# A change to a kernel

A Trainium2 kernel in Tile. Each change is traced through the code before it is run; then its result is given, and at the end why.

## The inputs

From the reference program:

~~~python
D_MODEL = 1024
BATCH = 1
SEQ = 256
DEPTH = 1
CONV_CH = 512
CONV_KERNEL = 31
ATTN_HEADS = 4
ATTN_HEAD_DIM = 64
ATTN_V_DIM = 2 * ATTN_HEAD_DIM
ATTN_WIDTH = ATTN_HEADS * ATTN_V_DIM
MIX_WIDTH = CONV_CH + ATTN_WIDTH
IN_COLS = 2 * CONV_CH + 3 * ATTN_WIDTH
N_EXPERTS = 32
TOP_K = 4
D_FF = D_MODEL
SWIGLU_LIMIT = 7.0
SWIGLU_ALPHA = 1.702
Q_BLOCK = 128
ROW_BLOCK = 256
N_MOD = 6
EPS = 1e-5
kernel_name = "hymba_conformer_diffattn_moe_adaln"
_drawn_inputs = setup_inputs
def setup_inputs(seed: int = 0) -> dict:
    key = jax.random.key(seed)
    ks = jax.random.split(key, 24)
    L, D, E = DEPTH, D_MODEL, N_EXPERTS
    n = lambda k, shape, s: jax.random.normal(k, shape, jnp.float32) * s
    return {
        "x": n(ks[0], (BATCH, SEQ, D), 1.0),
        "c": n(ks[1], (BATCH, D), 1.0),
        "w_ada": n(ks[2], (L, D, N_MOD * D), 0.5 * D ** -0.5),
        "b_ada": n(ks[3], (L, N_MOD * D), 0.02),
        "norm1_g": 1.0 + n(ks[4], (L, D), 0.02),
        "w_in": n(ks[5], (L, D, IN_COLS), D ** -0.5),
        "q_norm_g": 1.0 + n(ks[6], (L, ATTN_HEAD_DIM), 0.02),
        "k_norm_g": 1.0 + n(ks[7], (L, ATTN_HEAD_DIM), 0.02),
        "lambda_q1": n(ks[8], (L, ATTN_HEAD_DIM), 0.1),
        "lambda_k1": n(ks[9], (L, ATTN_HEAD_DIM), 0.1),
        "lambda_q2": n(ks[10], (L, ATTN_HEAD_DIM), 0.1),
        "lambda_k2": n(ks[11], (L, ATTN_HEAD_DIM), 0.1),
        "subln_g": 1.0 + n(ks[12], (L, ATTN_V_DIM), 0.02),
        "conv_w": n(ks[13], (L, CONV_KERNEL, CONV_CH), CONV_KERNEL ** -0.5),
        "conv_b": n(ks[14], (L, CONV_CH), 0.02),
        "conv_ln_g": 1.0 + n(ks[15], (L, CONV_CH), 0.02),
        "conv_ln_b": n(ks[16], (L, CONV_CH), 0.02),
        "w_out": n(ks[17], (L, MIX_WIDTH, D), MIX_WIDTH ** -0.5),
        "norm2_g": 1.0 + n(ks[18], (L, D), 0.02),
        "w_router": n(ks[19], (L, D, E), D ** -0.5),
        "b_router": n(ks[20], (L, E), 0.01),
        "w_gate_up": n(ks[21], (L, E, D, 2 * D_FF), D ** -0.5),
        "b_gate_up": n(ks[22], (L, E, 2 * D_FF), 0.02),
        "w_down": n(ks[23], (L, E, D_FF, D), D_FF ** -0.5),
        "b_down": n(jax.random.fold_in(key, 99), (L, E, D), 0.02),
    }
def setup_inputs(seed=0):
    import zlib
    import numpy as np
    out = dict(_drawn_inputs(seed))
    spreads = {}
    factors = {'norm1_g': 6.111,
     'q_norm_g': 8.0,
     'k_norm_g': 8.0,
     'lambda_q1': 3.524,
     'lambda_k1': 8.0,
     'lambda_q2': 8.0,
     'subln_g': 7.83,
     'conv_b': 8.0,
     'conv_ln_g': 8.0,
     'conv_ln_b': 8.0,
     'norm2_g': 3.878,
     'b_router': 4.593,
     'b_gate_up': 8.0,
     'b_down': 8.0}
    for name, (base, spread) in spreads.items():
        noise = np.random.default_rng([zlib.crc32(name.encode()), seed]).standard_normal(out[name].shape)
        drawn = base * np.exp(spread * noise) if base else spread * noise
        out[name] = __import__('jax').numpy.asarray(drawn.astype(out[name].dtype))
    for name, factor in factors.items():
        out[name] = (out[name] * factor).astype(out[name].dtype)
    return out
~~~

## The kernel

This version passes the check below.

~~~python
import concourse.bass as bass
import concourse.tile as tile
from concourse import mybir
F32 = mybir.dt.float32
BF = mybir.dt.bfloat16
I32 = mybir.dt.int32
AF = mybir.ActivationFunctionType
OP = mybir.AluOpType
AX = mybir.AxisListType
ET = mybir.EngineType
PSUM = bass.MemoryType.PSUM
T = 256
NT = 2
KD = 8
NE = 32
EPS = 1e-5
LAM0 = 0.2
SLOPES = [2.0 ** (-2 * (h + 1)) for h in range(4)]
PC = {}
_n = 0
for _name, _w in (("c", 8), ("n1", 8), ("n2", 8), ("bada", 48), ("cw", 124), ("cb", 4), ("lg", 4), ("lb", 4),
                  ("qg", 1), ("kg", 1), ("sg", 1), ("lam", 256), ("br", 32), ("wr", 256)):
    PC[_name] = (_n, _n + _w)
    _n += _w
NPAR = _n
def hybrid_layer(tc, xT_d, par_d, ada_d, win_d, wout_d, bgu_d, bdn_d, wgu_d, wdn_d, out_d):
    nc = tc.nc
    V, A, G, TE = nc.vector, nc.scalar, nc.gpsimd, nc.tensor
    opened = []
    def pool(**kw):
        p = tc.tile_pool(reuse_waits="tile", **kw)
        r = p.__enter__()
        opened.append((r, p))
        return r
    def close(r):
        i = [j for j, (a, _) in enumerate(opened) if a is r][0]
        opened.pop(i)[1].__exit__(None, None, None)
    cp = pool(name="keep", bufs=1, side="left")
    ringA = pool(name="ringA", bufs=8, side="left")
    ringW = pool(name="ringW", bufs=4, side="left")
    mid = pool(name="mid", bufs=1, side="left")
    early = pool(name="early", bufs=1, side="right")
    par = mid.tile([128, NPAR], F32, name="par")
    nc.sync.dma_start(par, par_d)
    xT = cp.tile([128, KD, T], F32, name="xT")
    for i in range(2):
        nc.sync.dma_start(xT[:, 4 * i:4 * i + 4], xT_d[:, 4 * i:4 * i + 4])
    def pc(name, i=None, j=None):
        a, b = PC[name]
        if i is None:
            return par[:, a:b]
        return par[:, a + i:a + (i + 1 if j is None else j)]
    def chunk(src, pl=ringA):
        t = pl.tile([128, 2048], F32, name="w")
        nc.sync.dma_start(t, src)
        return t
    ADA, WI, WO = {}, {}, {}
    def load_ada(s, q):
        ADA[s, q] = chunk(ada_d[s, q])
    pad = early.tile([128, 4, T + 31], F32, name="pad")
    acc = early.tile([128, 4, T], F32, name="acc")
    mean512 = early.tile([128, 128], F32, name="mean512")
    lp = early.tile([128, 2, 64], F32, name="lp")
    sq1 = early.tile([128, KD, T], F32, name="hT")
    qT = early.tile([128, 4, T], F32, name="qT")
    kT = early.tile([128, 4, T], F32, name="kT")
    alibi = early.tile([128, 4, NT, T], BF, name="alibi")
    bgu = early.tile([NE, 2048], F32, name="s8")
    vt = early.tile([128, NT, 512], F32, name="vt")
    b3m = early.tile([NE, 2048], BF, name="osb")
    dist = early.tile([128, NT, T], F32, name="sqq")
    for q in range(4):
        load_ada(1, q)
        load_ada(0, q)
        WI[0, q] = chunk(win_d[q])
    for c in range(2):
        WI[1, c] = chunk(win_d[4 + c])
    load_ada(4, 0)
    load_ada(4, 1)
    nc.sync.dma_start(bgu, bgu_d)
    for c in range(2):
        WI[2, c] = chunk(win_d[6 + c])
    load_ada(4, 2)
    load_ada(4, 3)
    for c in range(2):
        WI[3, c] = chunk(win_d[8 + c])
    fold_w = [ringW.tile([128, 2048], F32, name="w") for i in range(2)]
    for s in (3, 2):
        for q in range(4):
            load_ada(s, q)
    WO[0] = [chunk(wout_d[0, c], ringW) for c in range(2)]
    dgrid = mid.tile([128, 128], I32, name="dgrid")
    G.iota(dgrid, pattern=[[1, 128]], base=0, channel_multiplier=-1)
    iota = cp.tile([128, T], F32, name="iota")
    G.iota(iota, pattern=[[1, T]], base=1, channel_multiplier=0, allow_small_or_imprecise_dtypes=True)
    G.iota(dist, pattern=[[-128, NT], [1, T]], base=0, channel_multiplier=-1,
           allow_small_or_imprecise_dtypes=True)
    def rms_scale(ss, n, width, tag, between=lambda: None):
        m, r, t, u = [(cp if tag == "2" and i == 1 else mid).tile([128, width], I32 if i == 2 else F32, name=x + tag)
                      for i, x in enumerate(("rm", "rr", "rsi", "rsu"))]
        V.tensor_scalar(m, ss, 1.0 / n, EPS, op0=OP.mult, op1=OP.add)
        between()
        V.tensor_scalar(t, m.bitcast(I32), -0.5, 1597463007.0, op0=OP.mult, op1=OP.add)
        y = t.bitcast(F32)
        for i in range(3):
            V.tensor_tensor(u, y, y, OP.mult)
            between()
            V.scalar_tensor_tensor(u, u, -0.5, m, op0=OP.mult, op1=OP.mult)
            between()
            V.scalar_tensor_tensor(r if i == 2 else y, u, 1.5, y, op0=OP.add, op1=OP.mult)
            between()
        return r
    order = tc.manual_schedule(engines={ET.PE, ET.DVE, ET.Activation, ET.SP, ET.Pool})
    order.__enter__()
    zero = mid.tile([128, 512], BF, name="zero")
    V.memset(zero, 0.0)
    identf = cp.tile([128, 128], F32, name="identf")
    V.tensor_scalar(identf, dgrid, 0.0, None, op0=OP.is_equal)
    V.memset(mean512, 1.0 / 512)
    V.memset(pad[:, :, 0:15], 0.0)
    V.memset(pad[:, :, 15 + T:], 0.0)
    fold = mid.tile([128, 32], F32, name="fold")
    V.tensor_add(fold, identf[:, 0:32], identf[:, 32:64])
    V.tensor_add(fold, fold, identf[:, 64:96])
    V.tensor_add(fold, fold, identf[:, 96:128])
    cwp = mid.tile([128, 4, 32], F32, name="cwp")
    V.memset(cwp[:, :, 31:], 0.0)
    quad = mid.tile([128, 1], F32, name="quad")
    V.memset(quad, 0.0)
    for i in range(4):
        V.memset(quad[32 * i:32 * i + 1], 1.0)
    ps_c = pool(name="ps_c", bufs=1, space=PSUM, side="right")
    pcr = [ps_c.tile([128, 512], F32, name=f"cr{i}") for i in range(2)]
    for i in range(8):
        TE.matmul(pcr[i % 2], zero[:, 0:128], zero, start=True, stop=True)
    cs = mid.tile([128, KD], F32, name="cs")
    A.activation(cs, pc("c"), AF.Sigmoid)
    V.tensor_mul(cs, cs, pc("c"))
    V.tensor_copy(cwp[:, :, 0:31], pc("cw").rearrange("p (j i) -> p j i", i=31))
    crow = cp.tile([128, 1024], F32, name="crow")
    for h in range(2):
        for k in range(4):
            TE.transpose(pcr[h][:, k * 128:k * 128 + 128], cs[:, 4 * h + k:4 * h + k + 1].to_broadcast([128, 128]),
                         identf)
    for h in range(2):
        A.activation(crow[:, 512 * h:512 * h + 512], pcr[h], AF.Copy)
    modT = cp.tile([128, 6, KD], F32, name="modT")
    pcw = ps_c.tile([128, 4, 32], F32, name="ss")
    cwq = cwp.rearrange("p j (g s) -> p (j g) s", s=4)
    for b in range(4):
        for i in range(4):
            TE.matmul(pcw[32 * i:32 * i + 32, b], identf[:, 32 * b:32 * b + 32], cwq[:, :, i], start=True, stop=True)
    cwr = mid.tile([128, 4, 4, 8], F32, name="cwr")
    A.activation(cwr.rearrange("p b j g -> p b (j g)"), pcw, AF.Copy)
    def make_folds(i):
        V.tensor_tensor(fold_w[i].rearrange("p (n b c) -> p n b c", b=4, c=32),
                        fold[:, None, None, :].to_broadcast([128, 16, 4, 32]),
                        cwr[:, :, 2 * i:2 * i + 2].rearrange("p b j g -> p (j g) b")[:, :, :, None]
                        .to_broadcast([128, 16, 4, 32]), OP.mult)
    make_folds(1)
    def mod(s, q, halves=(0, 1)):
        for i in halves:
            w = ADA[s, q][:, i * 1024:i * 1024 + 1024]
            V.scalar_tensor_tensor(w, w, 1.0, crow, op0=OP.mult, op1=OP.mult,
                                   accum_out=modT[:, s, 2 * q + i:2 * q + i + 1])
        if 1 not in halves:
            return
        m = modT[:, s, 2 * q:2 * q + 2]
        V.tensor_add(m, m, pc("bada", 8 * s + 2 * q, 8 * s + 2 * q + 2))
    for q in range(4):
        part = slice(2 * q, 2 * q + 2)
        A.activation(sq1[:, part], xT[:, part], AF.Square)
    ssr = ps_c.tile([128, T], F32, name="ss")
    for k in range(KD):
        g = k % 4 * 32
        TE.matmul(ssr[g:g + 32], mean512[:, 0:32], sq1[:, k], start=k < 4, stop=k > 3)
    ssrow = mid.tile([128, T], F32, name="ssrow")
    A.activation(ssrow, ssr, AF.Copy)
    ss1 = ps_c.tile([128, NT], F32, name="ss")
    for t in range(NT):
        TE.matmul(ss1[:, t:t + 1], ssrow[:, t * 128:t * 128 + 128], quad, start=True, stop=True)
    a1 = mid.tile([128, KD], F32, name="a1")
    def scale1(q):
        ks = slice(2 * q, 2 * q + 2)
        V.scalar_tensor_tensor(a1[:, ks], modT[:, 1, ks], 1.0, pc("n1", 2 * q, 2 * q + 2), op0=OP.add, op1=OP.mult)
    r1 = rms_scale(ss1, 2, NT, "1")
    mod(1, 0)
    scale1(0)
    mod(0, 0)
    rb = ps_c.tile([128, T], F32, name="rb")
    for t in range(NT):
        TE.transpose(rb[:, t * 128:t * 128 + 128], r1[:, t:t + 1].to_broadcast([128, 128]), identf)
    hT = early.tile([128, KD, T], F32, name="hT")
    def norm_x(q):
        ks = slice(2 * q, 2 * q + 2)
        V.tensor_mul(hT[:, ks], xT[:, ks], rb[:, None, :].to_broadcast([128, 2, T]))
    def make_h(q):
        for k in range(2 * q, 2 * q + 2):
            if k % 2:
                A.activation(hT[:, k], hT[:, k], AF.Identity, scale=a1[:, k:k + 1], bias=modT[:, 0, k:k + 1])
            else:
                V.tensor_scalar(hT[:, k], hT[:, k], a1[:, k:k + 1], modT[:, 0, k:k + 1],
                                op0=OP.mult, op1=OP.add)
    pcv = [ps_c.tile([128, 2, T], F32, name=f"cv{j}") for j in range(4)]
    def conv_in(q, j):
        for g in range(2):
            for kk in range(2):
                k = 2 * q + kk
                o = kk * 1024 + g * 512 + j * 128
                TE.matmul(pcv[j][:, g], WI[0, q][:, o:o + 128], hT[:, k], start=k == 0 and g == 0,
                          stop=k == KD - 1, skip_group_check=True)
    JS = (2, 3, 1, 0)
    XS = {}
    def spread(j):
        XS[j] = early.tile([128, 4, T + 28], F32, name="xs", bufs=2)
        for b in range(4):
            px = ps_s.tile([128, T + 28], F32, name="pt", bufs=2)
            for i in range(4):
                TE.matmul(px[32 * i:32 * i + 32], identf[:, 32 * b:32 * b + 32],
                          pad[:, j, i:i + T + 28], start=True, stop=True)
            A.activation(XS[j][:, b], px, AF.Copy)
    def conv(j):
        pcn = ps_s.tile([128, T], F32, name="pc")
        for g in range(8):
            for b in range(4):
                o = (j % 2 * 8 + g) * 128 + b * 32
                TE.matmul(pcn[32 * b:32 * b + 32], fold_w[j // 2][:, o:o + 32], XS[j][:, b, 4 * g:4 * g + T],
                          start=g == 0, stop=g == 7)
        A.activation(acc[:, j], pcn, AF.Identity, bias=pc("cb", j))
    tiny = mid.tile([128, 1], F32, name="tiny")
    def table(f):
        A.activation(tiny, identf[:, 0:1], f)
    b3 = cp.tile([96, 2048], BF, name="b3")
    identb = mid.tile([128, 128], BF, name="identb")
    before = mid.tile([128, 128], BF, name="before")
    onesb = mid.tile([128, 128], BF, name="onesb")
    ehot = cp.tile([96, NE], BF, name="ehot")
    eh = early.tile([96, 3, NE], F32, name="eh")
    lam = mid.tile([128, 2], F32, name="lam")
    gq8 = mid.tile([128, 1], F32, name="gq8")
    sg8 = mid.tile([128, 1], F32, name="sg8")
    for q in range(4):
        if q:
            mod(1, q)
            scale1(q)
            mod(0, q)
        norm_x(q)
        make_h(q)
        if q == 0:
            A.activation(dist, dist, AF.Abs)
        elif q == 1:
            for h in range(2):
                A.activation(alibi[:, h], dist, AF.Copy, scale=-SLOPES[h])
        elif q == 2:
            for h in range(2, 4):
                A.activation(alibi[:, h], dist, AF.Copy, scale=-SLOPES[h])
        else:
            table(AF.Sigmoid)
        for j in JS:
            conv_in(q, j)
            if q == 3:
                sg = early.tile([128, T], F32, name="qn", bufs=2)
                A.activation(sg, pcv[j][:, 1], AF.Sigmoid)
                V.tensor_mul(pad[:, j, 15:15 + T], pcv[j][:, 0], sg)
                if j == JS[1]:
                    make_folds(0)
    close(ps_c)
    ps_s = pool(name="ps_s", bufs=1, space=PSUM, side="right")
    mixT = mid.tile([128, KD, T], F32, name="mixT")
    pall = early.tile([128, 8, T], F32, name="s8")
    osb = early.tile([128, 8, 128], F32, name="osb")
    PQ, SQ = {}, {}
    def proj(w, t):
        PQ[w, t] = ps_s.tile([128, 512], F32, name="pq", bufs=4)
        for k in range(KD):
            TE.matmul(PQ[w, t], hT[:, k, t * 128:t * 128 + 128],
                      WI[1 + w, k // 4][:, (k % 4) * 512:(k % 4) * 512 + 512], start=k == 0, stop=k == KD - 1)
    def head_squares(w, t):
        if t == 0:
            SQ[w] = mid.tile([128, NT, 8], F32, name=f"sq{w}")
        sq = early.tile([128, 512], F32, name="sqq")
        A.activation(sq, PQ[w, t], AF.Square)
        V.tensor_reduce(SQ[w][:, t], sq.rearrange("p (g i) -> p g i", i=64), axis=AX.X, op=OP.add)
    def head_norm(w):
        r = rms_scale(SQ[w].rearrange("p a b -> p (a b)"), 64, 16, f"q{w}")
        for t in range(NT):
            qn = early.tile([128, 8, 64], F32, name="qn", bufs=2)
            V.tensor_mul(qn, PQ[w, t].rearrange("p (g i) -> p g i", i=64),
                         r[:, 8 * t:8 * t + 8, None].to_broadcast([128, 8, 64]))
            PQ[w, t] = qn
    def head_turn(w, t):
        qn = PQ[w, t]
        tp = ps_s.tile([128, 4, 128], F32, name="pt", bufs=2)
        for h in range(4):
            TE.transpose(tp[:, h], qn[:, 2 * h:2 * h + 2].rearrange("p a b -> p (a b)"), identf)
        ts = slice(t * 128, t * 128 + 128)
        A.activation((qT, kT)[w][:, :, ts], tp, AF.Copy, scale=(gq8, pc("kg"))[w])
    SC, SM = {}, {}
    def scores(h):
        SC[h] = sp = [ps_s.tile([128, NT, T], F32, name="pq", bufs=4) for c in range(2)]
        for t in range(NT):
            for c in range(2):
                cs_ = slice(64 * c, 64 * c + 64)
                TE.matmul(sp[c][:, t], qT[cs_, h, t * 128:t * 128 + 128], kT[cs_, h], start=t == 0, stop=False,
                          skip_group_check=True)
        for c in range(2):
            TE.matmul(sp[c], identb, alibi[:, h], start=False, stop=True, skip_group_check=True)
    def softmax(h):
        sp = SC.pop(h)
        nm = early.tile([128, 2, NT], F32, name="nm", bufs=2)
        for c in range(2):
            V.tensor_reduce(nm[:, c], sp[c], axis=AX.X, op=OP.max, negate=True)
        p1 = early.tile([128, NT, T], F32, name="p1", bufs=2)
        sm = early.tile([128, 2, NT], F32, name="smx", bufs=2)
        for c in range(2):
            for t in range(NT):
                A.activation(p1[:, t] if c else pall[:, 2 * h + t], sp[c][:, t], AF.Exp, bias=nm[:, c, t:t + 1],
                             accum_out=sm[:, c, t:t + 1])
        SM[h] = p1, sm
    def difference(h):
        p1, sm = SM.pop(h)
        V.reciprocal(sm, sm)
        V.tensor_mul(sm[:, 1], sm[:, 1], nlam.to_broadcast([128, NT]))
        for t in range(NT):
            p0 = pall[:, 2 * h + t]
            V.tensor_scalar(p0, p0, sm[:, 0, t:t + 1], None, op0=OP.mult)
            V.scalar_tensor_tensor(p0, p1[:, t], sm[:, 1, t:t + 1], p0, op0=OP.mult, op1=OP.add)
    PO = {}
    def turn_p(h):
        for u in (2 * h, 2 * h + 1):
            pt = ps_s.tile([128, NT, 128], F32, name="pt", bufs=2)
            for kt in range(NT):
                TE.transpose(pt[:, kt], pall[:, u, kt * 128:kt * 128 + 128], identf)
            A.activation(pall[:, u], pt.rearrange("p a b -> p (a b)"), AF.Copy)
    def attend(u):
        h = u // 2
        if u % 4 == 0:
            PO[u // 4] = ps_s.tile([128, 4, 128], F32, name="po")
        po = PO[u // 4][:, u % 4]
        for kt in range(NT):
            TE.matmul(po, pall[:, u, kt * 128:kt * 128 + 128], vt[:, kt, h * 128:h * 128 + 128], start=kt == 0, stop=kt == NT - 1)
    def head_out(i, **kw):
        sq = early.tile([128, 4, 128], F32, name="sqq")
        A.activation(sq, PO[i], AF.Square)
        ss = mid.tile([128, 4], F32, name="sso", bufs=2)
        V.tensor_reduce(ss, sq, axis=AX.X, op=OP.add)
        ro = rms_scale(ss, 128, 4, f"o{i}", **kw)
        V.tensor_mul(osb[:, 4 * i:4 * i + 4], PO[i], ro[:, :, None].to_broadcast([128, 4, 128]))
    def head_mix(h):
        pt = ps_s.tile([128, NT, 128], F32, name="pt", bufs=2)
        for t in range(NT):
            TE.transpose(pt[:, t], osb[:, 2 * h + t], identf)
        A.activation(mixT[:, 4 + h], pt.rearrange("p a b -> p (a b)"), AF.Copy, scale=sg8)
    proj(0, 0)
    spread(2)
    head_squares(0, 0)
    mod(4, 0)
    V.tensor_scalar(identb, dgrid, 0.0, None, op0=OP.is_equal)
    V.tensor_scalar(before, dgrid, 0.0, None, op0=OP.is_gt)
    V.memset(onesb, 1.0)
    V.tensor_scalar(gq8, pc("qg"), 0.125, None, op0=OP.mult)
    V.tensor_scalar(sg8, pc("sg"), 1.0 - LAM0, None, op0=OP.mult)
    proj(0, 1)
    conv(2)
    spread(3)
    A.activation(b3[0:32], bgu, AF.Copy)
    mod(4, 1)
    head_squares(0, 1)
    head_norm(0)
    proj(1, 0)
    conv(3)
    spread(1)
    V.tensor_sub(bgu, bgu, b3[0:32])
    A.activation(b3m, bgu, AF.Copy)
    for t in range(NT):
        head_turn(0, t)
    mod(4, 2)
    head_squares(1, 0)
    V.tensor_sub(bgu, bgu, b3m)
    A.activation(b3[32:64], b3m, AF.Copy)
    A.activation(b3[64:96], bgu, AF.Copy)
    proj(1, 1)
    spread(0)
    mod(4, 3)
    for i in range(2):
        V.tensor_mul(lp[:, i], pc("lam", 128 * i, 128 * i + 64), pc("lam", 128 * i + 64, 128 * i + 128))
    V.tensor_reduce(lam, lp, axis=AX.X, op=OP.add)
    head_squares(1, 1)
    head_norm(1)
    A.activation(lam, lam, AF.Exp)
    nlam = mid.tile([128, 1], F32, name="nlam")
    V.tensor_sub(nlam, lam[:, 1:2], lam[:, 0:1])
    V.tensor_scalar(nlam, nlam, -LAM0, None, op0=OP.add)
    proj(2, 0)
    for t in range(NT):
        head_turn(1, t)
    scores(0)
    A.activation(vt[:, 0], PQ[2, 0], AF.Copy)
    mod(3, 0)
    proj(2, 1)
    softmax(0)
    A.activation(vt[:, 1], PQ[2, 1], AF.Copy)
    scores(1)
    mod(3, 1, (0,))
    difference(0)
    conv(1)
    softmax(1)
    turn_p(0)
    scores(2)
    mod(3, 1, (1,))
    difference(1)
    conv(0)
    WO[1] = [chunk(wout_d[1, c], ringW) for c in range(2)]
    for q in range(4):
        load_ada(5, q)
    mu = ps_s.tile([128, T], F32, name="pc")
    for j in JS:
        TE.matmul(mu, mean512, acc[:, j], start=j == JS[0], stop=j == JS[-1])
    softmax(2)
    turn_p(1)
    for u in range(4):
        attend(u)
    scores(3)
    V.tensor_sub(acc, acc, mu[:, None, :].to_broadcast([128, 4, T]))
    sqc = early.tile([128, 4, T + 31], F32, name="pad")
    A.activation(sqc[:, :, :T], acc, AF.Square)
    difference(2)
    softmax(3)
    vsr = ps_s.tile([128, T], F32, name="pc")
    for j in range(4):
        TE.matmul(vsr[32 * j:32 * j + 32], mean512[:, 0:32], sqc[:, j, :T], start=True, stop=True)
    vrow = mid.tile([128, T], F32, name="ssrow")
    A.activation(vrow, vsr, AF.Copy)
    vs = ps_s.tile([128, 2], F32, name="pc")
    for t in range(NT):
        TE.matmul(vs[:, t:t + 1], vrow[:, t * 128:t * 128 + 128], quad, start=True, stop=True)
    turn_p(2)
    rv = rms_scale(vs, 1, NT, "c")
    rbc = ps_s.tile([128, T], F32, name="pc")
    for t in range(NT):
        TE.transpose(rbc[:, t * 128:t * 128 + 128], rv[:, t:t + 1].to_broadcast([128, 128]), identf)
    difference(3)
    table(AF.Sigmoid)
    for j in range(4):
        V.tensor_mul(acc[:, j], acc[:, j], rbc)
        A.activation(sqc[:, j, :T], acc[:, j], AF.Sigmoid, scale=pc("lg", j), bias=pc("lb", j))
        V.tensor_scalar(acc[:, j], acc[:, j], pc("lg", j), pc("lb", j), op0=OP.mult, op1=OP.add)
    for j in range(4):
        V.tensor_mul(mixT[:, j], acc[:, j], sqc[:, j, :T])
    head_out(0)
    turn_p(3)
    for u in range(4, 8):
        attend(u)
    po4 = [ps_s.tile([128, 2, T], F32, name="pq", bufs=4) for i in range(4)]
    def out_proj(d, i, ks, first=False, last=False):
        for k in ks:
            o = (k % 2) * 1024 + d * 128
            TE.matmul(po4[d // 2][:, d % 2], WO[i][k // 2][:, o:o + 128], mixT[:, 4 * i + k],
                      start=first and k == 0 and d % 2 == 0, stop=last and k == 3, skip_group_check=True)
    a2 = cp.tile([128, KD], F32, name="a2")
    for d in range(2):
        out_proj(d, 0, range(4), True)
    head_out(1)
    for h in range(2):
        head_mix(h)
    mod(3, 2)
    for d in range(2, 6):
        out_proj(d, 0, range(4), True)
    V.scalar_tensor_tensor(a2, modT[:, 4], 1.0, pc("n2"), op0=OP.add, op1=OP.mult)
    wr = mid.tile([128, KD, NE], F32, name="wr")
    V.tensor_mul(wr, pc("wr").rearrange("p (k e) -> p k e", e=NE), a2[:, :, None].to_broadcast([128, KD, NE]))
    mod(3, 3)
    for h in (2, 3):
        head_mix(h)
    for d in (6, 7):
        out_proj(d, 0, range(4), True)
    sh2 = modT[:, 3]
    rbias = mid.tile([128, NE], F32, name="rbias")
    sb = ps_s.tile([128, NE], F32, name="pc")
    for k in range(KD):
        TE.matmul(sb, sh2[:, k:k + 1].to_broadcast([128, 128]), pc("wr", 32 * k, 32 * k + 32),
                  start=k == 0, stop=k == KD - 1)
    mod(2, 0)
    mod(2, 1)
    V.tensor_add(rbias, sb, pc("br"))
    for i in range(3):
        V.tensor_scalar(eh[:, i], dgrid[:96, :NE], -32.0 * i, None, op0=OP.is_equal)
    V.tensor_add(eh[:, 0], eh[:, 0], eh[:, 1])
    V.tensor_add(ehot, eh[:, 0], eh[:, 2])
    close(early)
    ringB = pool(name="ringB", bufs=7, side="right")
    late = pool(name="late", bufs=1, side="right")
    pattern = [ringA] * 8 + [ringB] * 7 + [ringW] * 4
    counter = [0]
    def wtile():
        pl = pattern[(counter[0]) % len(pattern)]
        counter[0] += 1
        return pl.tile([128, 2048], F32, name="w")
    def wchunk(src):
        t = wtile()
        nc.sync.dma_start(t, src)
        return t
    x2 = xT
    xtok = cp.tile([128, NT, 1024], F32, name="xtok")
    ss2 = ps_s.tile([128, 2], F32, name="po")
    pl = ps_s.tile([128, NT, NE], F32, name="pc")
    S2 = {}
    s2all = late.tile([128, T], F32, name="s2all")
    ones1 = late.tile([128, 1], F32, name="ones1")
    G.memset(ones1, 1.0)
    def residual(d):
        V.scalar_tensor_tensor(x2[:, d], po4[d // 2][:, d % 2], modT[:, 2, d:d + 1], xT[:, d],
                               op0=OP.mult, op1=OP.add)
        if d:
            S2[d] = late.tile([128, T], F32, name="s2", bufs=2)
        A.activation(S2[d] if d else s2all, x2[:, d], AF.Square)
    def add_squares(d):
        V.tensor_add(s2all, s2all, S2[d])
    def route(d):
        for t in range(NT):
            ts = slice(t * 128, t * 128 + 128)
            TE.matmul(pl[:, t], x2[:, d, ts], wr[:, d], start=d == 0 and t == 0, stop=d == KD - 1,
                      skip_group_check=True)
    def squares(s2, first):
        for t in range(NT):
            TE.matmul(ss2[:, t:t + 1], s2[:, t * 128:t * 128 + 128], ones1, start=first and t == 0, stop=not first,
                      skip_group_check=True)
    def turn_x(t, q):
        px = ps_s.tile([128, 4, 128], F32, name="pt", bufs=2)
        for i in range(4):
            TE.transpose(px[:, i], x2[:, 4 * q + i, t * 128:t * 128 + 128], identf)
        A.activation(xtok[:, t, q * 512:q * 512 + 512], px.rearrange("p a b -> p (a b)"), AF.Copy)
    MODS = {0: (2, 2), 1: (2, 3), 3: (5, 0), 4: (5, 1), 6: (5, 2), 5: (5, 3)}
    before_d = None
    for d in (0, 1, 2, 3, 4, 6, 5, 7):
        out_proj(d, 1, range(4), last=True)
        residual(d)
        if d in MODS:
            mod(*MODS[d])
        if before_d is not None:
            route(before_d)
            if before_d:
                add_squares(before_d)
        before_d = d
        if d in (6, 7):
            turn_x(d - 6, 0)
    squares(s2all, True)
    route(KD - 1)
    squares(S2[7], False)
    for t in range(NT):
        turn_x(t, 1)
    warm = ps_s.tile([128, 512], F32, name="pt", bufs=2)
    for i in range(8):
        TE.matmul(warm, zero[:, 0:128], zero, start=True, stop=True)
    r2 = rms_scale(ss2, 1024, NT, "2")
    L = cp.tile([128, NT, NE], F32, name="L")
    m8 = cp.tile([128, NT, 8], F32, name="m8")
    mk = cp.tile([128, NT, NE], F32, name="mk")
    eq = mid.tile([128, NT, NE], F32, name="eq")
    need = mid.tile([128, NT], F32, name="need")
    cum = mid.tile([128, NT, NE], F32, name="cum")
    ge = cp.tile([128, NT, NE], F32, name="ge")
    nmx = cp.tile([128, NT], F32, name="nmx")
    gs = cp.tile([128, NT], F32, name="gs")
    mkb = mid.tile([128, NT, NE], BF, name="mkb")
    for t in range(NT):
        V.scalar_tensor_tensor(L[:, t], pl[:, t], r2[:, t:t + 1], rbias, op0=OP.mult, op1=OP.add)
    for t in range(NT):
        V.max(m8[:, t], L[:, t])
    fourth = m8[:, :, 3:4].to_broadcast([128, NT, NE])
    V.tensor_tensor(eq, L, fourth, OP.is_equal)
    V.tensor_tensor(mk, L, fourth, OP.is_gt)
    V.tensor_reduce(need, mk, axis=AX.X, op=OP.add, negate=True)
    for t in range(NT):
        V.tensor_tensor_scan(cum[:, t], eq[:, t], eq[:, t], 0.0, op0=OP.add, op1=OP.max)
    V.tensor_scalar(need, need, 4.0, None, op0=OP.add)
    for t in range(NT):
        V.scalar_tensor_tensor(eq[:, t], cum[:, t], need[:, t:t + 1], eq[:, t], op0=OP.is_le, op1=OP.mult)
    V.tensor_add(mkb, mk, eq)
    pp = ps_s.tile([128, 3, NE], F32, name="pt", bufs=2)
    TE.matmul(pp[:, 0], before, mkb[:, 0], start=True, stop=True)
    TE.matmul(pp[:, 1], onesb, mkb[:, 0], start=True, stop=False)
    TE.matmul(pp[:, 1], before, mkb[:, 1], start=False, stop=True)
    TE.matmul(pp[:, 2], onesb, mkb[:, 0], start=True, stop=False)
    TE.matmul(pp[:, 2], onesb, mkb[:, 1], start=False, stop=True)
    warm = ps_s.tile([128, 512], F32, name="pt", bufs=2)
    for i in range(6):
        TE.matmul(warm, zero[:, 0:128], zero, start=True, stop=True)
    V.tensor_add(mk, mk, eq)
    pos = cp.tile([128, NT, NE], F32, name="pos")
    V.scalar_tensor_tensor(pos, pp[:, 0:2], 1.0, mk, op0=OP.add, op1=OP.mult)
    counts = cp.tile([1, NE + 2], F32, name="counts")
    V.tensor_copy(counts[:, :NE], pp[0:1, 2])
    cnt = cp.tile([1, NE + 2], I32, name="cnt")
    XG, S, O, PP = {}, {}, {}, {}
    def affine(dst, src, k):
        if k % 2:
            A.activation(dst, src, AF.Identity, scale=a2[:, k:k + 1], bias=sh2[:, k:k + 1])
        else:
            V.tensor_scalar(dst, src, a2[:, k:k + 1], sh2[:, k:k + 1], op0=OP.mult, op1=OP.add)
    def hots(es, name, weight):
        hot = wk.tile([128, NT, 2, 64], F32, name=name)
        for t in range(NT):
            for i, e in enumerate(es):
                V.tensor_scalar(hot[:, t, i], iota[:, 0:64], pos[:, t, e:e + 1], weight(t, e),
                                op0=OP.is_equal, op1=OP.mult)
        return hot.rearrange("p a b c -> p a (b c)")
    def gate_hots(es):
        return hots(es, "hotg", lambda t, e: ge[:, t, e:e + 1])
    def prep_hot(p):
        PP[p] = hots((2 * p, 2 * p + 1), "hot", lambda t, e: r2[:, t:t + 1])
        XG[p] = wk.tile([128, KD, 128], F32, name="xg", bufs=2)
    def gather(p, q, tag="misc"):
        px = ps_e.tile([128, 4, 128], F32, name=tag)
        for i in range(4):
            k = 4 * q + i
            for t in range(NT):
                TE.matmul(px[:, i], xtok[:, t, k * 128:k * 128 + 128], PP[p][:, t], start=t == 0, stop=t == NT - 1)
        return px
    def gathered(p, q, px):
        for i in range(4):
            affine(XG[p][:, 4 * q + i], px[:, i], 4 * q + i)
    def prep_s(p, hot, tag="pg"):
        px = ps_e.tile([128, NT, 128], F32, name=tag)
        for t in range(NT):
            TE.transpose(px[:, t], hot[:, t], identf)
        S[p] = wk.tile([128, NT, 128], F32, name="s", bufs=2)
        A.activation(S[p], px, AF.Copy)
    def scatter(p):
        for d in range(KD):
            TE.matmul(Y[d // 2][:, d % 2], O[p][:, d * 128:d * 128 + 128], S[p].rearrange("p a b -> p (a b)"),
                      start=False, stop=False, skip_group_check=True)
    def scatter_one(d):
        TE.matmul(Y[d // 2][:, d % 2], O[NE // 2 - 1][0:64, d * 128:d * 128 + 128],
                  S[NE // 2 - 1].rearrange("p a b -> p (a b)")[0:64], start=False, stop=False, skip_group_check=True)
    def bias(e, g, tag=None):
        P = ps_e.tile([128, 512], F32, name=tag or ("pg", "pu")[g])
        for n in range(2):
            o = g * 1024 + n * 512
            TE.matmul(P[64 * n:64 * n + 64], ehot[:, e:e + 1].to_broadcast([96, 64]), b3[:, o:o + 512],
                      start=True, stop=False)
        return P
    def gate_up(P, xg, W, between=None):
        for k in range(KD):
            if between:
                between(k)
            for n in range(2):
                o = (k % 2) * 1024 + n * 512
                TE.matmul(P[64 * n:64 * n + 64], xg[:, k], W[k // 2][:, o:o + 512], start=False, stop=k == KD - 1)
        return P
    def act_g(P, sg=None):
        gp = wk.tile([128, 512], F32, name="gp")
        V.tensor_scalar(gp, P, 7.0, None, op0=OP.min)
        if sg is None:
            sg = wk.tile([128, 512], F32, name="sg")
        A.activation(sg, gp, AF.Sigmoid, scale=1.702)
        V.tensor_mul(sg, gp, sg)
        return sg
    def act_u(P, sg, out=None):
        y = wk.tile([128, 512], F32, name="gp")
        V.tensor_scalar(y, P, -7.0, 7.0, op0=OP.max, op1=OP.min)
        out = y if out is None else out
        V.scalar_tensor_tensor(out, y, 1.0, sg, op0=OP.add, op1=OP.mult)
        return out
    def turn(y, yT=None):
        px = ps_e.tile([128, 4, 128], F32, name="pu")
        for j in range(4):
            TE.transpose(px[:, j], y[:, j * 128:j * 128 + 128], identf)
        if yT is None:
            yT = wk.tile([128, 4, 128], F32, name="yT")
        A.activation(yT[:, 0:2], px[:, 0:2], AF.Copy)
        V.tensor_copy(yT[:, 2:4], px[:, 2:4])
        return yT
    def down_part(W, f, n):
        if W is LAST:
            return W[2 * n + f // 4][:, (f % 4) * 512:(f % 4) * 512 + 512]
        o = (f % 2) * 1024 + n * 512
        return W[f // 2][:, o:o + 512]
    def down(yT, W):
        P = ps_e.tile([128, 512], F32, name="pd")
        for f in range(8):
            for n in range(2):
                half, j = divmod(f, 4)
                TE.matmul(P[64 * n:64 * n + 64], yT[:, j, half * 64:half * 64 + 64], down_part(W, f, n),
                          start=f == 0, stop=f == 7)
        return P
    def extra_hot(e, b):
        hot = wk.tile([128, NT, 64], F32, name="hx")
        for t in range(NT):
            V.tensor_scalar(hot[:, t], iota[:, 64 * b:64 * b + 64], pos[:, t, e:e + 1], r2[:, t:t + 1],
                            op0=OP.is_equal, op1=OP.mult)
        return hot
    def extra_gate(e, b, W, hot):
        xg = more2.rearrange("p (k s) -> p k s", k=KD)
        for q, tag in enumerate(("misc", "pd")):
            px = ps_e.tile([128, 4, 64], F32, name=tag)
            for i in range(4):
                k = 4 * q + i
                for t in range(NT):
                    TE.matmul(px[:, i], xtok[:, t, k * 128:k * 128 + 128], hot[:, t], start=t == 0, stop=t == NT - 1)
            for i in range(4):
                affine(xg[:, 4 * q + i], px[:, i], 4 * q + i)
        hg = more1.rearrange("p (t c s) -> p t c s", t=NT, c=2)
        for t in range(NT):
            V.tensor_scalar(hg[:, t], iota[:, None, 64 * b:64 * b + 64].to_broadcast([128, 2, 64]),
                            pos[:, t, e:e + 1], ge[:, t, e:e + 1], op0=OP.is_equal, op1=OP.mult)
        act_g(gate_up(bias(e, 0), xg, W), more3)
        px = ps_e.tile([128, NT, 128], F32, name="misc")
        for t in range(NT):
            TE.transpose(px[:, t], more1[:, t * 128:t * 128 + 128], identf)
        A.activation(more1.rearrange("p (a b) -> p a b", a=NT), px, AF.Copy)
    def extra_up(e, W):
        xg = more2.rearrange("p (k s) -> p k s", k=KD)
        act_u(gate_up(bias(e, 1, "pg"), xg, W), more3, more3)
    def extra_down(W):
        P = down(turn(more3, more2.rearrange("p (a b) -> p a b", a=4)), W)
        V.tensor_copy(more2[0:64], P[0:64])
        A.activation(more2[64:128], P[64:128], AF.Copy)
        for d in range(KD):
            hs = slice(d // 4 * 64, d // 4 * 64 + 64)
            TE.matmul(Y[d // 2][:, d % 2], more2[hs, (d % 4) * 128:(d % 4) * 128 + 128], more1[hs],
                      start=False, stop=False, skip_group_check=True)
    def extra(e, b, W, D):
        extra_gate(e, b, W[0:4], extra_hot(e, b))
        extra_up(e, W[4:8])
        extra_down(D)
    def count(i, engines=(ET.PE, ET.Activation, ET.DVE)):
        return nc.values_load(cnt[0:1, i:i + 1], engines=engines, min_val=0, max_val=2 * T,
                              skip_runtime_bounds_check_because="a count of tokens")
    LAST = []
    def expert_weights(e, again=False):
        gu = [wchunk(wgu_d[e, c // 4, c % 4]) for c in range(8)]
        if e < NE - 1 or again:
            return gu, [wchunk(wdn_d[e, c]) for c in range(4)]
        for n in range(2):
            for g in range(2):
                t = wtile()
                for c in range(2):
                    nc.sync.dma_start(t.rearrange("p (f d) -> p f d", d=512)[:, 2 * c:2 * c + 2],
                                      wdn_d[e, 2 * g + c].rearrange("p (f d) -> p f d", d=1024)[:, :, 512 * n:512 * n + 512])
                LAST.append(t)
        return gu, LAST
    close(late)
    close(ps_s)
    close(mid)
    wk = pool(name="work", bufs=1, side="left")
    ps_y = pool(name="ps_y", bufs=1, space=PSUM, side="left")
    ps_e = pool(name="ps_e", bufs=1, space=PSUM, side="right")
    more1 = wk.tile([128, 256], F32, name="more1")
    more2 = wk.tile([128, 512], F32, name="more2")
    more3 = wk.tile([128, 512], F32, name="more3")
    Y = [ps_y.tile([128, 2, T], F32, name=f"y{i}") for i in range(4)]
    prep_hot(0)
    first = [gather(0, 0), gather(0, 1, "pd")]
    for q in range(2):
        gathered(0, q, first[q])
    PG = bias(0, 0)
    V.tensor_reduce(counts[:, NE:NE + 1], counts[:, :NE], axis=AX.X, op=OP.max)
    V.tensor_scalar(counts[:, NE + 1:], counts[:, NE - 1:NE], 64.0, counts[:, NE:NE + 1], op0=OP.add, op1=OP.max)
    V.tensor_copy(cnt, counts)
    V.tensor_scalar(nmx, m8[:, :, 0], -1.0, None, op0=OP.mult)
    for t in range(NT):
        A.activation(ge[:, t], L[:, t], AF.Exp, bias=nmx[:, t:t + 1])
    V.tensor_mul(ge, ge, mk)
    V.tensor_reduce(gs, ge, axis=AX.X, op=OP.add)
    V.reciprocal(gs, gs)
    V.tensor_mul(ge, ge, gs[:, :, None].to_broadcast([128, NT, NE]))
    bdn = wk.tile([NE, 1024], F32, name="o")
    nc.gpsimd.dma_start(bdn, bdn_d)
    gT = wk.tile([NE, T], F32, name="s", bufs=2)
    def turn_gates(k):
        if k == 6:
            pgt = ps_e.tile([128, T], F32, name="pu")
            for t in range(NT):
                TE.transpose(pgt[0:32, t * 128:t * 128 + 128], ge[:, t], identf)
            V.tensor_copy(gT, pgt[0:32])
    for e in range(NE):
        p, i = divmod(e, 2)
        W, D = expert_weights(e)
        xg = XG[p][:, :, 64 * i:64 * i + 64]
        hx = extra_hot(e, 1)
        sg = act_g(gate_up(PG, xg, W[0:4], None if e else turn_gates))
        n = count(e)
        with tc.If(n > 64):
            extra_gate(e, 1, W[0:4], hx)
        if i == 0 and p + 1 < NE // 2:
            prep_hot(p + 1)
        last = e == NE - 1
        if e == NE - 2:
            hotg = gate_hots((e, e + 1))
            hotd = hots((e + 1, e + 1), "hot", lambda t, e: ge[:, t, e:e + 1])
        elif i == 1 and not last:
            hotg = gate_hots((e - 1, e))
        y = act_u(gate_up(bias(e, 1), xg, W[4:8], scatter_one if last else None), sg)
        if last:
            prep_s(p + 1, hotd, "misc")
        if e == NE - 2 or i == 1 and not last:
            prep_s(p, hotg)
        if p + 1 < NE // 2:
            px = gather(p + 1, i)
        yT = turn(y)
        if p + 1 < NE // 2:
            gathered(p + 1, i, px)
        with tc.If(n > 64):
            extra_up(e, W[4:8])
        if i == 0 and p:
            scatter(p - 1)
        if e == 0:
            for d in range(KD):
                TE.matmul(Y[d // 2][:, d % 2], bdn[:, d * 128:d * 128 + 128], gT, start=d % 2 == 0, stop=False,
                          skip_group_check=True)
        if last:
            break
        PG = bias(e + 1, 0)
        P = down(yT, D)
        if i == 0:
            O[p] = wk.tile([128, 1024], F32, name="o")
        for h in range(2):
            dst = O[p][64 * i:64 * i + 64, 512 * h:512 * h + 512]
            if h == 0:
                V.tensor_copy(dst, P[0:64])
            else:
                A.activation(dst, P[64:128], AF.Copy)
        with tc.If(n > 64):
            extra_down(D)
    def add_out(d):
        V.scalar_tensor_tensor(x2[:, d], Y[d // 2][:, d % 2], modT[:, 5, d:d + 1], x2[:, d],
                               op0=OP.mult, op1=OP.add)
        if d % 2:
            nc.sync.dma_start(out_d[:, d - 1:d + 1], x2[:, d - 1:d + 1])
    ends = []
    for h in range(2):
        P = ps_e.tile([128, 512], F32, name=("pd", "pg")[h])
        for f in range(8):
            half, j = divmod(f, 4)
            o = f % 2 * 64
            TE.matmul(P[o:o + 64], yT[:, j, half * 64:half * 64 + 64], down_part(D, f, h), start=f < 2, stop=f > 5)
        o = wk.tile([128, 512], F32, name=("gp", "sg")[h])
        V.tensor_copy(o[:, 0:256], P[:, 0:256])
        A.activation(o[:, 256:512], P[:, 256:512], AF.Copy)
        ends.append(o)
    for d in range(KD):
        j = d % 4
        TE.matmul(Y[d // 2][:, d % 2], ends[d // 4][:, j * 128:j * 128 + 128], S[p + 1].rearrange("p a b -> p (a b)"),
                  start=False, stop=d % 2 == 1, skip_group_check=True)
        if d % 2:
            add_out(d - 1)
            add_out(d)
    every = (ET.PE, ET.Activation, ET.DVE, ET.SP)
    nil = wk.tile([128, 256], F32, name="hot").bitcast(BF)
    V.memset(nil, 0.0)
    late_n = count(NE + 1, every)
    with tc.If(late_n > 128):
        for j in range(4):
            TE.matmul(Y[j].rearrange("p a b -> p (a b)"), nil[:, 0:128], nil, start=True, stop=False,
                      skip_group_check=True)
    with tc.If(n > 64):
        extra_down(D)
    most_n = count(NE, every)
    with tc.If(most_n > 128):
        for e in range(NE):
            n = count(e, every)
            with tc.If(n > 128):
                W, D = expert_weights(e, True)
                extra(e, 2, W, D)
                with tc.If(n > 192):
                    extra(e, 3, W, D)
    with tc.If(late_n > 128):
        for d in range(KD):
            add_out(d)
    order.__exit__(None, None, None)
    for r, p in reversed(opened):
        p.__exit__(None, None, None)
def kernel(**inputs):
    import numpy as np
    import concourse.bacc as bacc
    from concourse.bass_utils import run_bass_kernel_spmd
    a = {k: np.asarray(v) for k, v in inputs.items()}
    def cols(v):
        return v.reshape(-1, 128).T
    def rows(v):
        return np.broadcast_to(v.reshape(1, -1), (128, v.size))
    par = np.concatenate([
        cols(a["c"][0]), cols(a["norm1_g"][0]), cols(a["norm2_g"][0]), cols(a["b_ada"][0]),
        a["conv_w"][0].reshape(31, 4, 128).transpose(2, 1, 0).reshape(128, 124),
        cols(a["conv_b"][0]), cols(a["conv_ln_g"][0]), cols(a["conv_ln_b"][0]),
        np.concatenate([a["q_norm_g"][0]] * 2)[:, None], np.concatenate([a["k_norm_g"][0]] * 2)[:, None],
        a["subln_g"][0][:, None],
        rows(np.concatenate([a[f"lambda_{n}"][0] for n in ("q1", "k1", "q2", "k2")])),
        rows(a["b_router"][0]),
        a["w_router"][0].reshape(8, 128, 32).transpose(1, 0, 2).reshape(128, 256)], axis=1)
    w_in = a["w_in"][0]
    win = np.empty((10, 128, 2048), np.float32)
    win[:4] = w_in[:, :1024].reshape(4, 2, 128, 1024).transpose(0, 2, 1, 3).reshape(4, 128, 2048)
    win[4:] = w_in[:, 1024:].reshape(2, 4, 128, 3, 512).transpose(3, 0, 2, 1, 4).reshape(6, 128, 2048)
    arrays = {
        "xT": a["x"][0].reshape(256, 8, 128).transpose(2, 1, 0),
        "par": par,
        "ada": a["w_ada"][0].T.reshape(6, 4, 2, 128, 1024).transpose(0, 1, 3, 2, 4).reshape(6, 4, 128, 2048),
        "win": win,
        "wout": a["w_out"][0].reshape(2, 2, 2, 128, 1024).transpose(0, 1, 3, 2, 4).reshape(2, 2, 128, 2048),
        "bgu": a["b_gate_up"][0],
        "bdn": a["b_down"][0],
        "wgu": a["w_gate_up"][0].reshape(32, 4, 2, 128, 2, 1024).transpose(0, 4, 1, 3, 2, 5)
                                .reshape(32, 2, 4, 128, 2048),
        "wdn": a["w_down"][0].reshape(32, 4, 2, 128, 1024).transpose(0, 1, 3, 2, 4).reshape(32, 4, 128, 2048),
    }
    arrays = {f"in_{k}_dram": np.ascontiguousarray(v) for k, v in arrays.items()}
    nc = bacc.Bacc("TRN2", target_bir_lowering=False, num_devices=1)
    args = [nc.dram_tensor(k, v.shape, mybir.dt.from_np(v.dtype), kind="ExternalInput").ap()
            for k, v in arrays.items()]
    args.append(nc.dram_tensor("out_0_dram", (128, 8, 256), F32, kind="ExternalOutput").ap())
    with tile.TileContext(nc) as tc:
        hybrid_layer(tc, *args)
    r = run_bass_kernel_spmd(nc, [arrays], core_ids=[0])
    got = np.asarray(r.results[0]["out_0_dram"])
    return np.ascontiguousarray(got.transpose(2, 1, 0)).reshape(1, 256, 1024)
~~~

## The check

Each version is built for the chip and then run in the instruction-level simulator with its race detector on. The run must end, and the outputs must be finite and agree with the reference within bounds. A version can fail by a data race, a semaphore race, a deadlock, NaN or inf, wrong values, a read of memory that it has not written, or a refusal by the build. The simulator fills memory that was never written with NaN and refuses most reads of bytes that still belong to an earlier tile. Tile gives a tile its slot at its first write; tiles of one tag take their slots in the order in which the code first writes them, while other ready work may be reordered; a deadlock over slots is found when the kernel is built.

## Change 1, to the kernel above

~~~diff
--- before.py
+++ after.py
@@ -677,13 +677,47 @@
         o = (f % 2) * 1024 + n * 512
         return W[f // 2][:, o:o + 512]
     def down(yT, W):
-        P = ps_e.tile([128, 512], F32, name="pd")
+        P = ps_e.tile([128, 512], F32, name="misc")
         for f in range(8):
             for n in range(2):
                 half, j = divmod(f, 4)
                 TE.matmul(P[64 * n:64 * n + 64], yT[:, j, half * 64:half * 64 + 64], down_part(W, f, n),
                           start=f == 0, stop=f == 7)
         return P
+    def bias_q(e, g):
+        P = ps_e.tile([128, 2, 256], F32, name=("pg", "pu")[g])
+        for q in range(4):
+            o = g * 1024 + q * 256
+            TE.matmul(P[32 * q:32 * q + 32], ehot[:, e:e + 1].to_broadcast([96, 32]),
+                      b3[:, None, o:o + 256].to_broadcast([96, 2, 256]), start=True, stop=False,
+                      skip_group_check=True)
+        return P
+    def gate_up_q(P, xg, W, m, between=None):
+        def part(b):
+            for k in range(KD):
+                if between and not b:
+                    between(k)
+                for q in range(4):
+                    o = (k % 2) * 1024 + q * 256
+                    TE.matmul(P[32 * q:32 * q + 32, b], xg[:, k, 32 * b:32 * b + 32], W[k // 2][:, o:o + 256],
+                              start=False, stop=k == KD - 1 and b == 0, skip_group_check=True)
+        with tc.If(m > 32):
+            part(1)
+        part(0)
+        return P.rearrange("p b c -> p (b c)")
+    def down_q(yT, W, m):
+        P = PD
+        def part(b):
+            for f in range(8):
+                for q in range(4):
+                    o = (f % 2) * 1024 + q * 256
+                    TE.matmul(P[32 * q:32 * q + 32, b], yT[:, 2 * b + f % 2, f // 2 * 32:f // 2 * 32 + 32],
+                              W[f // 2][:, o:o + 256], start=f == 0 and b == 0, stop=f == 7,
+                              skip_group_check=True)
+        part(0)
+        with tc.If(m > 32):
+            part(1)
+        return P
     def extra_hot(e, b):
         hot = wk.tile([128, NT, 64], F32, name="hx")
         for t in range(NT):
@@ -692,7 +726,7 @@
         return hot
     def extra_gate(e, b, W, hot):
         xg = more2.rearrange("p (k s) -> p k s", k=KD)
-        for q, tag in enumerate(("misc", "pd")):
+        for q, tag in enumerate(("misc", "pu")):
             px = ps_e.tile([128, 4, 64], F32, name=tag)
             for i in range(4):
                 k = 4 * q + i
@@ -751,10 +785,12 @@
     more3 = wk.tile([128, 512], F32, name="more3")
     Y = [ps_y.tile([128, 2, T], F32, name=f"y{i}") for i in range(4)]
     prep_hot(0)
-    first = [gather(0, 0), gather(0, 1, "pd")]
+    PD = ps_e.tile([128, 2, 256], F32, name="pd")
+    V.memset(PD[:, 1], 0.0)
+    first = [gather(0, 0), gather(0, 1, "pu")]
     for q in range(2):
         gathered(0, q, first[q])
-    PG = bias(0, 0)
+    PG = bias_q(0, 0)
     V.tensor_reduce(counts[:, NE:NE + 1], counts[:, :NE], axis=AX.X, op=OP.max)
     V.tensor_scalar(counts[:, NE + 1:], counts[:, NE - 1:NE], 64.0, counts[:, NE:NE + 1], op0=OP.add, op1=OP.max)
     V.tensor_copy(cnt, counts)
@@ -778,20 +814,27 @@
         p, i = divmod(e, 2)
         W, D = expert_weights(e)
         xg = XG[p][:, :, 64 * i:64 * i + 64]
+        last = e == NE - 1
         hx = extra_hot(e, 1)
-        sg = act_g(gate_up(PG, xg, W[0:4], None if e else turn_gates))
+        if last:
+            sg = act_g(gate_up(PG, xg, W[0:4]))
+        else:
+            m = count(e, (ET.PE,))
+            sg = act_g(gate_up_q(PG, xg, W[0:4], m, None if e else turn_gates))
         n = count(e)
         with tc.If(n > 64):
             extra_gate(e, 1, W[0:4], hx)
         if i == 0 and p + 1 < NE // 2:
             prep_hot(p + 1)
-        last = e == NE - 1
         if e == NE - 2:
             hotg = gate_hots((e, e + 1))
             hotd = hots((e + 1, e + 1), "hot", lambda t, e: ge[:, t, e:e + 1])
         elif i == 1 and not last:
             hotg = gate_hots((e - 1, e))
-        y = act_u(gate_up(bias(e, 1), xg, W[4:8], scatter_one if last else None), sg)
+        if last:
+            y = act_u(gate_up(bias(e, 1), xg, W[4:8], scatter_one), sg)
+        else:
+            y = act_u(gate_up_q(bias_q(e, 1), xg, W[4:8], m), sg)
         if last:
             prep_s(p + 1, hotd, "misc")
         if e == NE - 2 or i == 1 and not last:
@@ -811,16 +854,17 @@
                           skip_group_check=True)
         if last:
             break
-        PG = bias(e + 1, 0)
-        P = down(yT, D)
+        PG = bias(e + 1, 0) if e == NE - 2 else bias_q(e + 1, 0)
+        P = down_q(yT, D, m)
         if i == 0:
             O[p] = wk.tile([128, 1024], F32, name="o")
-        for h in range(2):
-            dst = O[p][64 * i:64 * i + 64, 512 * h:512 * h + 512]
-            if h == 0:
-                V.tensor_copy(dst, P[0:64])
-            else:
-                A.activation(dst, P[64:128], AF.Copy)
+        for b in range(2):
+            for q in range(4):
+                dst = O[p][64 * i + 32 * b:64 * i + 32 * b + 32, 256 * q:256 * q + 256]
+                if q % 2:
+                    A.activation(dst, P[32 * q:32 * q + 32, b], AF.Copy)
+                else:
+                    V.tensor_copy(dst, P[32 * q:32 * q + 32, b])
         with tc.If(n > 64):
             extra_down(D)
     def add_out(d):
@@ -830,7 +874,7 @@
             nc.sync.dma_start(out_d[:, d - 1:d + 1], x2[:, d - 1:d + 1])
     ends = []
     for h in range(2):
-        P = ps_e.tile([128, 512], F32, name=("pd", "pg")[h])
+        P = ps_e.tile([128, 512], F32, name=("pu", "pg")[h])
         for f in range(8):
             half, j = divmod(f, 4)
             o = f % 2 * 64
~~~

### Trace

1. Hunks in order.
 - `down` moves its PSUM tile from tag "pd" to "misc".
 - `bias_q`, `gate_up_q` and `down_q` are new. They use [128, 2, 256] fp32 tiles, so 2·256·4 = 2048 bytes, one bank. Partition 32q+s holds slot s of column quarter q, and b picks slots 0-31 or 32-63.
 - `extra_gate` uses "pu" in place of "pd".
 - `PD` takes "pd" for good, with `V.memset(PD[:, 1], 0.0)`. The first gather uses "pu", and `PG` comes from `bias_q`.
 - The expert loop gains `m = count(e, (ET.PE,))`, uses the quarter forms for e<31 and copies eight blocks into `O[p]`.
 - The tail `ends` uses "pu","pg".

2. Gate arithmetic, e=0. `bias_q` writes `P[32*q:32*q+32]` as [32,2,256] from `ehot` broadcast to [96,32] and `b3[:, None, o:o+256]` broadcast to [96,2,256]. For g=1, q=3, o = 1024+768 = 1792, and 1792+256 = 2048, the width of `b3`. The moving size is 512, one bank. `start=True` clears the bank for quadrant q only, so the four quarters do not clear each other. Both b halves then hold the bias with their bits set.

3. `gate_up_q` adds with `start=False` onto set bits. Weight offset: k=7, q=3 gives 1024+768 = 1792, ending at 2048 in `W[3]`. The stationary operand is `xg[:, k, 32*b:32*b+32]`, which is [128,32]. With m≤32 the b=1 half stays at the bias, which is finite and written. The stop flag sits only on b=0, under `skip_group_check=True`; the passing `Y` groups likewise put stop only on odd d and read the even d.

4. Does the transpose keep the quarters aligned? `y` has free index b·256+c. `turn` cuts it into j = 2b + c//128 with columns 32q+s. The hidden row is q·256+c, so f = 2q + c//128. `down_q` reads `yT[:, 2 * b + f % 2, f // 2 * 32:...]`. For f=0: block 2b, columns 0-31. For f=5: q=2, block 2b+1, columns 64-95. For f=7: block 2b+1, columns 96-127. The weights `W[f // 2][:, (f%2)*1024 + q*256]` are rows of tile f. All agree.

5. Copy out: `dst = O[p][64 * i + 32 * b:..., 256 * q:...]` from `P[32 * q:32 * q + 32, b]`. Partition 64i+32b+s is the slot row of `S[p]`, whose order is `hot[:, t, i]` with 64 slots. For i=1, b=1 it ends at 128. Starts are 0/32/64/96 with 32 partitions. Each copy has one input, so no pair of SBUF inputs lies in different quadrants.

6. Can the skipped half hurt? `down_q` sets start at f==0, b==0. The Trainium skill's PSUM page states that start clears bits over the bank and written quadrants, not the data, and that unwritten bytes stay readable. So with m≤32, `PD[:, 1]` keeps zeros from the memset or an earlier expert's finite result. With m>32, the first b=1 matmul meets clear bits and overwrites, and f=1..7 add. The memset runs before the loop, so the first read at e=0 is of written bytes on all 128 partitions.

7. Does the stale half reach the output? It goes into rows 32-63 of `O[p]`, multiplied by `S[p]`. `iota` has base 1 and `pos` is the 1-based rank, so when count≤32 no `pos` equals 33..64. Those `hotg` columns, hence those rows of `S[p]`, are zero. Finite times zero adds nothing. A count of 33 satisfies `m > 32`, so the border slot is computed.

8. Slots, all `bufs=1`. "misc", "pd", "pg", "pu" are four banks, beside four in `ps_y`, eight in all. At the start: gather in misc and pu, both read by `gathered`; then pg for `PG`. At e=0, k=6, `turn_gates` writes "pu" after `gathered` has read it, and `V.tensor_copy(gT, ...)` frees it. Then `bias_q(0, 1)` takes it.

9. Middle trip e=5, all extra branches taken. `extra_gate` takes misc, pu, pg, misc after `act_g` has read PG. `bias_q(5,1)` takes pu, `prep_s` pg, `gather` misc, `turn` pu, `gathered` empties misc, `extra_up` uses pg. Then `PG` holds pg across `down_q` into `PD`. `extra_down` uses pu and misc, both empty. Nothing needs pg while PG is held.

10. Last trips. At e=30, `PG = bias(e + 1, 0)` gives the old [128,512] layout for e=31, which uses `gate_up` and the tail. `down_q` at e=30 has ordinary `D`, since `LAST` is filled only for e=31. At e=31, `prep_s(..., "misc")` is read by its copy; `ends` take pu after `yT` is copied, then pg. The later `extra_down` uses pu then misc, each with its readers already issued.

11. Does the memset of `PD` block in written order? It waits for a bank left by `ps_s`. The last users there are `pl`, `pp`, `ss2` and the warm tiles. Their DVE reads stand earlier on DVE, and the warm matmuls wait on nothing later. It is an fp32 write, legal for VectorE into PSUM.

12. Is `m` ready? `V.tensor_copy(cnt, counts)` follows `gathered` on DVE, which needs only the first gathers and `r2`, `a2`, all earlier. PE loads `cnt` as it already does for `n`. Both guarded bodies contain only matmuls, so a value on PE alone suffices.

13. Races on `PD`. One tile lives through 31 trips; part(0) of e+1 must follow eight reads of e. ScalarE and VectorE read alternate quarters of one bank, and PE writes it. The printed code has no manual waits; the tile tracker orders accesses to one tensor, same-bank pairs of engines included. The collision warning on the PSUM page concerns unordered engines.

14. A subtler place: in `gate_up_q`, `part(1)` is the first reader of `W[0..3]`, inside a branch. If the wait were counted as seen when skipped, `part(0)` would run ahead of the DMA. Both reads are recorded as separate accesses of the weight tile, and semaphores across branches are generated, not written here. The Trainium skill does not say how; no printed line drops the wait.

15. Weighing. No printed line breaks indices, slots, written bits or zero masking. The riskiest new access is the read of `PD[:, 1]` after a start that cleared its bits; `V.memset(PD[:, 1], 0.0)` and the zero rows of `S[p]` close it. The remaining doubt is the wait inside a PE-only branch. The forecast is that it passes.

Verdict before the run: it passes the check (chance of passing: 77 in 100).

### Result

The version passed the check. It also gave the right result on a Trainium2 chip.

## Why change 1 passed

A near version read memory that it had not written, or went out of bounds:

~~~text
RuntimeError: Attempt to read data for psum tensor pd_1718 (id: 98) accessed memory that's potentially conflicting with
  - pd_1382 (line 614, 
~~~

From that version to this one:

~~~diff
--- before.py
+++ after.py
@@ -678,5 +678,5 @@
         return W[f // 2][:, o:o + 512]
     def down(yT, W):
-        P = ps_e.tile([128, 512], F32, name="pd")
+        P = ps_e.tile([128, 512], F32, name="misc")
         for f in range(8):
             for n in range(2):
@@ -707,5 +707,5 @@
         return P.rearrange("p b c -> p (b c)")
     def down_q(yT, W, m):
-        P = ps_e.tile([128, 2, 256], F32, name="pd")
+        P = PD
         def part(b):
             for f in range(8):
@@ -727,5 +727,5 @@
     def extra_gate(e, b, W, hot):
         xg = more2.rearrange("p (k s) -> p k s", k=KD)
-        for q, tag in enumerate(("misc", "pd")):
+        for q, tag in enumerate(("misc", "pu")):
             px = ps_e.tile([128, 4, 64], F32, name=tag)
             for i in range(4):
@@ -786,5 +786,7 @@
     Y = [ps_y.tile([128, 2, T], F32, name=f"y{i}") for i in range(4)]
     prep_hot(0)
-    first = [gather(0, 0), gather(0, 1, "pd")]
+    PD = ps_e.tile([128, 2, 256], F32, name="pd")
+    V.memset(PD[:, 1], 0.0)
+    first = [gather(0, 0), gather(0, 1, "pu")]
     for q in range(2):
         gathered(0, q, first[q])
@@ -873,5 +875,5 @@
     ends = []
     for h in range(2):
-        P = ps_e.tile([128, 512], F32, name=("pd", "pg")[h])
+        P = ps_e.tile([128, 512], F32, name=("pu", "pg")[h])
         for f in range(8):
             half, j = divmod(f, 4)
~~~

The weakest place is the second half of the down-projection bank. With `m` at or below 32, `down_q` skips `part(1)`, yet the eight copies into `O[p]` read `P[32 * q:32 * q + 32, b]` for both values of `b`. The near version made a new tile for each expert, `P = ps_e.tile([128, 2, 256], F32, name="pd")`. Its skipped half was never written under that tile and still belonged to an earlier one. The message fits this: a read of `pd_1718` conflicting with `pd_1382`. It is cut short, so the read being one of these copies is likely, not named.

Here `P = PD` is one tile for all 31 trips, and `V.memset(PD[:, 1], 0.0)` writes that half before the first read. Every former user of "pd" moves to "misc" or "pu", so no other tile takes the bank. The deciding rule is the check's: the simulator refuses most reads of bytes that still belong to an earlier tile.

The PSUM page adds that a `first_mm` matmul clears bits over bank and quadrant, not data. So `part(0)` leaves the half as zeros or an earlier finite result, and a later `part(1)` first overwrites. `S[p]` is zero in the rows of unused slots, so the stale half adds nothing.

The trace in hindsight. The forecast was right, for the right cause: step 6 decided it, with step 7 showing that the stale half adds nothing and step 8 that the banks fit.

Step 7's "rows 32-63 of `O[p]`" holds only for i=0; for i=1 they are 96-127. Step 1's "The first gather uses "pu"" holds only for `gather(0, 1, "pu")`; `gather(0, 0)` stays in "misc", as step 8 has it. Step 8's "Then `bias_q(0, 1)` takes it" passes over the "pu" tile of `extra_gate`, which the code writes between the two. Step 11's "The last users there are `pl`, `pp`, `ss2` and the warm tiles" leaves out `po4`, four of the eight banks, last read by `residual`. Step 12's "needs only the first gathers and `r2`, `a2`" omits `sh2` in `affine`, `iota` and `pos` in `hots`, and `pp`, which `counts` copies.

Step 14 left the waits across a skipped branch to unseen code. The passing run shows no fault there for the tested counts; which branches ran is not shown.

To carry over. When a runtime branch may skip writing part of a PSUM tile that is always read, check that this tile, not an earlier one of its tag, was written there, and that the stale values are finite and multiplied by zero.
